# A change to a kernel

A Trainium2 kernel in raw Bass. Each change is traced through the code before it is run; then its result is given, and at the end why.

## The inputs

From the reference program:

~~~python
D_MODEL = 1024
BATCH = 1
SEQ = 256
DEPTH = 2
CHUNK = 64
D_FF = 4096
LN_EPS = 1e-5
NORM_EPS = 1e-6
H_A = 4
DK_A = 128
DV_A = 128
CONV_K = 4
A_QK = H_A * DK_A
A_V = H_A * DV_A
H_B = 4
D_B = 128
B_PREV = 8
REL_CLIP = 128
B_W = H_B * D_B
H_C = 8
HKV_C = 2
G_C = H_C // HKV_C
D_C = 64
WINDOW = 128
C_PREV = WINDOW // CHUNK
C_Q = H_C * D_C
C_KV = HKV_C * D_C
N_BRANCH = 3
IN_SPLITS = (A_QK, A_QK, A_V, H_A, H_A, A_V, B_W, B_W, B_W, C_Q, C_KV, C_KV)
D_IN = sum(IN_SPLITS)
N_EVEN = (DEPTH + 1) // 2
N_ODD = DEPTH // 2
EPS = 1e-6
ROPE_THETA = 10000.0
D_FF_2 = -(-(8 * D_MODEL) // (3 * 256)) * 256
CONV_WIDTH = D_MODEL // 2
POOL_WIDTH = D_MODEL - CONV_WIDTH
POOL_WINDOWS = (2, 4, 8, 16)
POOL_GROUP = POOL_WIDTH // len(POOL_WINDOWS)
SHORT_CONV_K = 3
EVEN_IN = 3 * CONV_WIDTH + POOL_WIDTH
HEAD_DIM = 64
NSA_WIDTH = D_MODEL // 2
NSA_HEADS = NSA_WIDTH // HEAD_DIM
NSA_KV_GROUPS = 2
GROUP_SIZE = NSA_HEADS // NSA_KV_GROUPS
KV_WIDTH = NSA_KV_GROUPS * HEAD_DIM
def setup_inputs(seed=0):
    out = dict(first_inputs(seed))
    for name, value in second_inputs(seed + 1).items():
        if name != "x":
            out[name + "_2"] = value
    return out
def setup_inputs(seed=0):
    import zlib
    import numpy as np
    out = dict(_drawn_inputs(seed))
    spreads = {}
    factors = {'b_in': 8.0,
     'a_log': 3.249,
     'gdn_norm_g': 8.0,
     'rel_bias': 8.0,
     'sinks': 8.0,
     'b_gate': 8.0,
     'q_norm_2': 8.0,
     'k_norm_2': 8.0,
     'cmp_pos_2': 6.027,
     'conf_dw_b_2': 7.311,
     'conf_ln_g_2': 4.925,
     'conf_ln_b_2': 8.0}
    for name, (base, spread) in spreads.items():
        noise = np.random.default_rng([zlib.crc32(name.encode()), seed]).standard_normal(out[name].shape)
        drawn = base * np.exp(spread * noise) if base else spread * noise
        out[name] = jnp.asarray(drawn.astype(out[name].dtype))
    for name, factor in factors.items():
        out[name] = (out[name] * factor).astype(out[name].dtype)
    return out
~~~

## The kernel

This version passes the check below. Parts that the changes do not touch are left out, as marked.

~~~python
from contextlib import ExitStack
from itertools import product
import numpy as np
import concourse.bass as bass
from concourse import mybir
ALU = mybir.AluOpType
ACT = mybir.ActivationFunctionType
AX = mybir.AxisListType.X
F = mybir.dt.float32
R = mybir.dt.float32r
P = 128
T = 256
# ... lines 13 to 59 left out
    before = np.where((i >= 64) & (j < 64), -NEG, abs(P + i - j))
# ... lines 61 to 79 left out
HALVES = [slice(0, 64), slice(64, P)]
CROSSED = [(HALVES[0], HALVES[1]), (HALVES[1], HALVES[0])]
QUADRANTS = [(r, r) for r in HALVES] + CROSSED
def csl(g):
    return slice(g * 64, g * 64 + 64)
def tsl(t):
    return slice(t * P, t * P + P)
# ... lines 87 to 97 left out
    def up(self, *events, by=1):
        self.count += by
        for event in events:
            self.value[event] = self.count
        return self.handle, by
class Signals:
    COMPUTE = [
# ... lines 105 to 115 left out
        "odd_v", "odd_a", "odd_g",
# ... lines 117 to 142 left out
        self.slots, self.after = [slot], after
        self.h, self.l = self.hi_out, self.lo_out = [self.part(v) for v in slot]
    def place_mixed(self, slot, after, mixed):
        self.slots, self.after, self.mixed = self.slots + [slot], self.after + after, mixed
# ... lines 147 to 152 left out
class Tiles:
    def __init__(self, nc, a, ctx):
# ... lines 155 to 168 left out
        self.PS = ctx.enter_context(nc.psum_tensor("PS", [P, 8, 512], F))
# ... lines 170 to 175 left out
        def at(kb, name, shape, dt=F):
# ... lines 177 to 182 left out
            return tile[tuple(slice(None) for _ in shape)]
# ... lines 184 to 262 left out
    def odd_tiles(self, at):
# ... lines 264 to 280 left out
        self.VCB = at(29.5, "VCB", [P, 4, 2, 64])
# ... lines 282 to 348 left out
class Program:
# ... lines 350 to 352 left out
    def wait_ge(self, name, event):
        sig = self.s[name]
        value = sig.value[event] if self.counted else 0
        if self.passed.get(name, 0) < value:
            self.passed[name] = value
            self.e.wait_ge(sig.handle, value)
# ... lines 359 to 361 left out
    def nothing(self, *args):
        pass
    begin = prepare = load_x = load = mix = cut = vectors = turn = turn_split = load_gb = load_rg = store = stored = nothing
    rows_part = cols_part = kv_part = residual = residual_last = keep_stats = norm_stats = norm_apply = rms_stats = nothing
    seven_part = seven_mix = seven_split = seven_ends = nothing
    tile_part = half_sum = silu_sum = hidden_sum = hidden_split = silu_gate = hidden = rel_begin = value_b = key_query = query_c = kv_out = kv_swap = kv_swapped = nothing
    decays_begin = decays_exp = decays_log = decays = z_gate = z_inputs = conv_in = conv_first = conv_taps = conv_silu = nothing
    scores = scores_c = sinks = alibi = softmax_max = softmax_exp = softmax_end = att_scale = att_turn = att_turned = att_out = out_hi = out_lo = nothing
    gate_bias = gate = branch_out = branch_a_out = gate_a = nothing
    gate_sums = gate_summed = gd_diag = gd_factors = gd_rows = gd_decay = gd_turn = gd_keys = gd_values = gd_products = gd_lower = gd_attend = nothing
    gd_flip = gd_flipped = gd_base = level_mask = level_first = level_mid = level_second = level_add = nothing
    gd_apply = gd_applied = gd_state = gd_new = gd_out = gd_update = gd_sum = gd_norm = nothing
    even_begin = pooled = mixed = convolved = even_values = channels = even_part = nothing
    odd_begin = load_w1 = odd_kv = odd_win = rotate = rotate_norms = keys_out = windows = odd_gate = odd_up = clear_vcb = nothing
    conv_out = conv_shift = conv_weights = conv_taps4 = conv_sum = paired = odd_q = cmp_hidden = cmp_turn = cmp_out = features = keys_double = nothing
    cmp_norm = cmp_keys = cmp_scores = cmp_probs = cmp_probs_turn = odd_scores = odd_max = odd_scale = odd_turn = odd_out = nothing
    conf_turn = conf_norm = conf_back = nothing
class TensorProgram(Program):
# ... lines 380 to 403 left out
    def rows_part(self, u, k0, t, parts, x, first, last):
        k = self.k
        self.wait_ge("lo", u.n)
        for kk in range(u.nk):
# ... lines 408 to 410 left out
            for off, width, bks in parts:
                if st:
                    self.emptied(bks[t])
                cs = slice(off, off + width)
# ... lines 415 to 435 left out
    def seven_part(self, u, kt, hs, bks, qs, x, first, last):
# ... lines 437 to 444 left out
        left, right = slice(0, 256), slice(256, 512)
# ... lines 446 to 570 left out
    def gd_products(self, l, j0, j1, b):
# ... lines 572 to 575 left out
        for g in range(8):
            for c, r in enumerate(HALVES):
                cols = slice(P * (g // 4) + 64 * c, P * (g // 4) + 64 * c + 64)
# ... lines 579 to 684 left out
    def conv_taps4(self, j, p, b):
        k = self.k
        self.wait_ge("odd_g", ("dg", 2 * j + p // 4))
# ... lines 688 to 690 left out
        for q in range(4):
            r = slice(32 * q, 32 * q + 32)
# ... lines 693 to 697 left out
    def paired(self, n, b):
        k = self.k
        self.wait_ge(f"d_pair{2 * n}", "landed")
        self.wait_ge(f"d_pair{2 * n + 1}", "landed")
        self.emptied(b)
        for g in range(2):
            ins = self.e.transpose(k.PS[:, b.n, tsl(g)], k.PRS[:, n, g].rearrange("p b d -> p (b d)"), k.ident)
        ins.then_inc(*self.s["mm"].up(b.full))
# ... lines 706 to 723 left out
    def features(self, kind, t, b):
        k = self.k
        if kind == "k":
            self.wait_ge("odd_g", ("kd", t))
# ... lines 728 to 754 left out
    def cmp_scores(self, bks):
# ... lines 756 to 761 left out
        for n in range(8):
            for par, b in enumerate(bks):
                r = slice(64 * par, 64 * par + 64)
# ... lines 765 to 795 left out
    def odd_out(self, I, b):
# ... lines 797 to 801 left out
        self.wait_ge("odd_a", ("vcb", 3))
        parts = [(x, kt) for x in range(2) for kt in range(t + 1)] + [None]
        for part, n in ([(part, n) for part in parts for n in range(2)] if t else
                        [(part, n) for n in range(2) for part in parts]):
            h = I.hs[n]
            if part is None:
                self.wait_ge("odd_a", "ptc")
                v, p = k.VCB[:, h // 2, h // 4, :], k.PTC[:, 2 * t + h % 2, :]
# ... lines 810 to 827 left out
class ScalarProgram(Program):
# ... lines 829 to 837 left out
    def cut(self, u):
# ... lines 839 to 842 left out
        if u.seven:
            self.wait_ge("mix", (u.n, "t4"))
            self.e.activation(u.hi_out, raw, ACT.Copy).then_inc(*self.s["hi"].up((u.n, "w")))
            self.e.activation(u.h2, u.mixed.rearrange("p k n -> p (k n)"), ACT.Copy).then_inc(*self.s["hi"].up(u.n))
            return
        self.e.activation(u.hi_out, raw, ACT.Copy).then_inc(*self.s["hi"].up(u.n))
    def turn_split(self, b, hi, lo, event):
        n = hi.shape[1]
        self.wait_ge("mm", b.full)
        self.e.activation(hi, self.k.PS[:, b.n, 0:n * P].rearrange("p (k n) -> p k n", k=n),
                          ACT.Copy).then_inc(*self.s["turn_hi"].up(event))
# ... lines 854 to 877 left out
    def half_sum(self, f, seq, sl, n, part, j, b, free):
        self.wait_each(free)
        self.wait_ge("mm", b.full)
        self.e.activation(f[2 + part][:, n, j * T:j * T + T], self.k.PS[:, b.n, 0:T],
                          ACT.Copy).then_inc(*self.s["ffn_a"].up((seq, sl, n, part, j)))
# ... lines 883 to 885 left out
    def hidden_split(self, f, seq, sl, n, event):
        kt = 4 * sl + 2 * n
        self.wait_ge("ffn_v", (seq, sl, n))
        self.e.activation(f[0][:, kt:kt + 2, :], f[3][:, n, :].rearrange("p (k n) -> p k n", k=2),
                          ACT.Copy).then_inc(*self.s["turn_hi"].up(event))
    def seven_split(self, f, hs, seq, sl, n, event):
        self.wait_ge("ffn_v", (seq, sl, n, "s4"))
        w = hs[0].shape[1]
        self.e.activation(hs[0], f[2][:, n, 0:w * P].rearrange("p (k n) -> p k n", k=w), ACT.Copy).then_inc(*self.s["turn_hi"].up(event))
    def seven_ends(self, seq, half, qs, q, scale, x_ready):
        self.wait_ge("mm", qs[0].full)
        self.e.activation(q, self.k.PS[:, qs[0].n, 0:256], ACT.Copy).then_inc(*self.s["ffn_a"].up((seq, "q1", half)))
# ... lines 898 to 911 left out
    def att_turned(self, A, b):
        n = len(A.blocks) * P
        self.wait_ge("mm", b.full)
        self.e.activation(A.pt[:, 0:n], self.k.PS[:, b.n, 0:n], ACT.Copy).then_inc(*self.s["att_a"].up((A.id, "pt")))
    def out_hi(self, event, b, nt, t0, t, hi, lo, rows=slice(0, P)):
        src = self.k.PS[rows, b.n, 0:nt * P].rearrange("p (k n) -> p k n", k=nt)
        self.wait_ge("mm", b.full)
        self.e.activation(hi[rows, t0:t0 + nt, tsl(t)], src, ACT.Copy).then_inc(*self.s["turn_hi"].up(event))
# ... lines 920 to 939 left out
    def conv_first(self, l, j):
        k = self.k
        self.wait_ge("proj_a", (l, "q", j))
        self.e.activation(k.QX[:, j, :], k.QP[:, j, 3:259], ACT.Copy,
# ... lines 944 to 963 left out
    def gd_flipped(self, l, n, to, b):
        k = self.k
        self.wait_ge("mm", b.full)
        self.e.activation(k.WF[to], k.PS[:, b.n, :], ACT.Copy).then_inc(*self.s["gdn_a"].up((l, to)))
    def level_mid(self, l, n, b, bx):
        k = self.k
        self.wait_ge("mm", b.full)
        self.e.activation(k.WF["PW"][:, 0:256], k.PS[:, b.n, 0:256], ACT.Copy)
        for r, to in CROSSED:
            ins = self.e.activation(k.WF["PW"][r, 256:512], k.PS[to, bx.n, 256:512], ACT.Copy)
        ins.then_inc(*self.s["gdn_a"].up((l, "pw", n)))
    def gd_applied(self, l, ub, wb):
        k = self.k
        for t in range(2):
            self.wait_ge("mm", ub[t].full)
            self.e.activation(k.W["UU"][:, 4 * t:4 * t + 4, :], k.PS[:, ub[t].n, :].rearrange("p (h n) -> p h n", h=4),
                              ACT.Copy).then_inc(*self.s["gdn_a"].up((l, "uu", t)))
        for c in range(2):
            self.wait_ge("mm", wb[c].full)
            self.e.activation(k.W["WT"][:, c], k.PS[:, wb[c].n, :].rearrange("p (g n) -> p g n", g=8),
                              ACT.Copy).then_inc(*self.s["gdn_a"].up((l, "wt", c)))
# ... lines 985 to 1006 left out
    def mixed(self, g, b):
        k = self.k
        self.wait_ge("mm", b.full)
        self.e.activation(k.YTH[:, 4 + g, :], k.PS[:, b.n, 0:T], ACT.Copy,
                          scale=k.vec["pool_scale"][:, g:g + 1]).then_inc(*self.s["even_a"].up(("yh", 4 + g)))
    def even_values(self, t, b):
        k = self.k
        self.wait_ge("mm", b.full)
        self.e.activation(k.RV[:, t, :], k.PS[:, b.n, :], ACT.Copy).then_inc(*self.s["even_a"].up(("rv", t)))
    def channels(self, t, b):
        k = self.k
        self.wait_ge("mm", b.full)
        self.wait_ge("even_g", "vp_pad")
        self.e.activation(k.VP[:, :, 16 + t * P:16 + t * P + P], k.PS[:, b.n, :].rearrange("p (k n) -> p k n", k=4),
                          ACT.Copy).then_inc(*self.s["even_a"].up(("vp", t)))
    def even_part(self, part, j, b):
        k = self.k
        if part == 1:
            self.wait_ge("mm", b.full)
            self.e.activation(k.CG[:, j, :], k.PS[:, b.n, 0:T], ACT.Copy).then_inc(*self.s["even_a"].up(("cg", j)))
        if part == 0:
            self.wait_ge("even_v", ("y", j))
            self.e.activation(k.YTH[:, j, :], k.YC[:, j, :], ACT.Copy).then_inc(*self.s["even_a"].up(("yh", j)))
    def odd_kv(self, t, b):
        k = self.k
        pv = k.PS[:, b.n, :].rearrange("p (x g d) -> p x g d", x=4, d=64)
        self.wait_ge("mm", b.full)
        self.e.activation(k.RT[t][:, 12:14, :], pv[:, 0], ACT.Copy)
        self.e.activation(k.VV[:, 2, t, :], k.PS[:, b.n, 128:256], ACT.Copy)
        self.e.activation(k.RT[t][:, 8:10, :], pv[:, 2], ACT.Copy)
        self.e.activation(k.VV[:, 0, t, :], k.PS[:, b.n, 384:512], ACT.Copy).then_inc(*self.s["odd_a"].up(("kv", t)))
    def odd_win(self, t, b):
        k = self.k
        self.wait_ge("mm", b.full)
        self.e.activation(k.RT[t][:, 10:12, :], k.PS[:, b.n, 0:128].rearrange("p (g d) -> p g d", d=64), ACT.Copy)
        self.e.activation(k.VV[:, 1, t, :], k.PS[:, b.n, 128:256], ACT.Copy)
        self.e.activation(k.SX[:, 256 + 24 * t:280 + 24 * t], k.PS[:, b.n, 256:280],
                          ACT.Sigmoid).then_inc(*self.s["odd_a"].up(("win", t), ("vv", t)))
    def rotate_norms(self, kind, h0, h1):
        k = self.k
        ms = k.MS[:, 0:24].rearrange("p (t h) -> p t h", t=2)[:, :, h0:h1]
        for t in range(2):
            self.wait_ge("odd_a", ("win", t) if kind == "k" else ("rq", t))
            self.e.activation(k.RO[t][:, h0:h1, :], k.RT[t][:, h0:h1, :],
                              ACT.Square).then_inc(*self.s["odd_a"].up(("rsq", kind, t)))
        self.wait_ge("odd_v", ("rsum", kind, 1))
        self.wait_ge("const_v", "eps")
        self.e.activation(ms, ms, ACT.Sqrt, bias=k.eps[1e-6], scale=1.0 / 64).then_inc(*self.s["odd_a"].up(("rroot", kind)))
    def odd_gate(self, j, b):
        k = self.k
        self.wait_ge("mm", b.full)
        self.e.activation(k.SGC[:, j, :], k.PS[:, b.n, 0:T], ACT.Tanh, scale=0.5).then_inc(*self.s["odd_a"].up(("sg", j)))
    def conv_sum(self, j0, b):
        k = self.k
        self.wait_ge("mm", b.full)
        self.wait_ge("vec", 2)
        for j in (j0, j0 + 1):
            self.e.activation(k.ZA[:, j, :], k.PS[:, b.n, j % 2 * T:j % 2 * T + T], ACT.Identity, scale=0.5,
                              bias=k.vec["conf_b"][:, j:j + 1]).then_inc(*self.s["odd_a"].up(("za", j)))
    def odd_q(self, t, b):
        k = self.k
        self.wait_ge("mm", b.full)
        self.e.activation(k.RT[t][:, 0:8, :], k.PS[:, b.n, :].rearrange("p (h d) -> p h d", d=64),
                          ACT.Copy).then_inc(*self.s["odd_a"].up(("rq", t)))
    def cmp_hidden(self, b):
        k = self.k
        self.wait_ge("mm", b.full)
        self.e.activation(k.G1, k.PS[:, b.n, 0:256], ACT.Gelu_apprx_tanh).then_inc(*self.s["odd_a"].up("g1"))
    def cmp_turn(self, b):
        k = self.k
        self.wait_ge("mm", b.full)
        for m in range(2):
            self.e.activation(k.GH[:, m], k.PS[:, b.n, tsl(m)].rearrange("p (g i) -> p g i", g=4)
                              .unsqueeze(2).to_broadcast([P, 4, 4, 32]), ACT.Copy).then_inc(*self.s["odd_a"].up(("gh", m)))
    def features(self, kind, t, b):
        k = self.k
        dst = k.KTT if kind == "k" else k.QTT
        self.wait_ge("mm", b.full)
        self.e.activation(dst[:, :, tsl(t)], k.PS[:, b.n, :].rearrange("p (k n) -> p k n", k=4),
                          ACT.Copy).then_inc(*self.s["odd_a"].up(("qkt", kind, t)))
# ... lines 1087 to 1103 stand in the diff
        self.e.activation(k.KCT, k.PS[:, b.n, 0:256].rearrange("p (g n) -> p g n", g=2)[:, :, 0:32],
                          ACT.Copy).then_inc(*self.s["odd_a"].up("kct"))
    def cmp_scores(self, bks):
        k = self.k
        self.wait_ge("odd_v", "cdiff")
        self.e.activation(k.PCM, k.PCM, ACT.Exp, scale=0.125).then_inc(*self.s["odd_a"].up("cexp"))
    def cmp_probs_turn(self, b):
        k = self.k
        self.wait_ge("mm", b.full)
        self.e.activation(k.PTC, k.PS[:, b.n, :].rearrange("p (m n) -> p m n", m=4), ACT.Copy).then_inc(*self.s["odd_a"].up("ptc"))
    def odd_turn(self, I, i, blocks, b):
        k = self.k
        c0 = i * 512
        self.wait_ge("mm", b.full)
        self.e.activation(I.pt[:, c0:c0 + 512], k.PS[:, b.n, :], ACT.Copy).then_inc(*self.s["odd_a"].up((I.id, "pt", i)))
    def conf_norm(self, t):
        k = self.k
        o = 44 + 8 * t
        self.wait_ge("odd_v", ("aggr", t))
        self.wait_ge("const_v", "eps")
        self.e.activation(k.ST[:, o:o + 1], k.ST[:, o + 7:o + 8], ACT.Sqrt, bias=k.eps[1e-6],
                          scale=1.0).then_inc(*self.s["odd_a"].up(("croot", t)))
    def conf_back(self, t, b):
        k = self.k
        self.wait_ge("mm", b.full)
        for j in range(4):
            ins = self.e.activation(k.ZS[:, j, tsl(t)], k.PS[:, b.n, tsl(j)], ACT.Silu,
                                    bias=k.vec["conf_lb"][:, j:j + 1], scale=k.vec["conf_lg"][:, j:j + 1])
        ins.then_inc(*self.s["odd_a"].up(("zs", t)))
        self.wait_ge("odd_a", ("zs", t))
        self.e.activation(k.OTH[:, 4:8, tsl(t)], k.ZS[:, :, tsl(t)], ACT.Copy).then_inc(*self.s["turn_hi"].up(("conf", t)))
class VectorProgram(Program):
    def begin(self):
        k = self.k
        self.e.memset(k.ST[:, 60:61], 1e-5)
        self.e.memset(k.ST[:, 62:63], 4e-5)
        self.e.memset(k.ST[:, 61:62], 1e-6).then_inc(*self.s["const_v"].up("eps"))
    def mix(self, u, mixed, free):
        k = self.k
        raw = u.raw(k)
        b11, b12, b21, b22 = [raw[:, m, c] for m in range(2) for c in (slice(0, 256), slice(256, 512))]
        t2, t3, t4 = [mixed[:, m, :] for m in range(3)]
        self.wait_ge(u.landed, u.n)
        self.wait_each(free)
        up = self.s["mix"].up
        self.e.tensor_tensor(t3, b22, b12, ALU.subtract).then_inc(*up((u.n, "t3")))
        self.wait_ge("mix", (u.n, "t3"))
        self.e.tensor_tensor(b12, b12, b11, ALU.subtract).then_inc(*up((u.n, "t1")))
        self.wait_ge("mix", (u.n, "t1"))
        self.e.tensor_tensor(t2, b22, b12, ALU.subtract).then_inc(*up((u.n, "t2")))
        self.wait_ge("mix", (u.n, "t2"))
        self.e.tensor_tensor(t4, b21, t2, ALU.subtract).then_inc(*up((u.n, "t4")))
    def cut(self, u):
        raw = u.raw(self.k)
        if u.seven:
            self.wait_ge("hi", (u.n, "w"))
            self.e.tensor_tensor(u.lo_out, raw, u.hi_out.bitcast(F), ALU.subtract).then_inc(*self.s["lo"].up((u.n, "w")))
            self.wait_ge("hi", u.n)
            self.wait_ge("mix", (u.n, "t4"))
            self.e.tensor_tensor(u.l2, u.mixed.rearrange("p k n -> p (k n)"), u.h2.bitcast(F),
                                 ALU.subtract).then_inc(*self.s["lo"].up(u.n))
            return
        self.wait_ge("hi", u.n)
        self.e.tensor_tensor(u.lo_out, raw, u.hi_out.bitcast(F), ALU.subtract).then_inc(*self.s["lo"].up(u.n))
    def vectors(self, g, b):
        k = self.k
        r, c0 = k.staged[g]
        self.wait_ge("mm", b.full)
        self.e.tensor_copy(k.VEC[:, c0:c0 + r], k.PS[:, b.n, 0:r]).then_inc(*self.s["vec"].up(g))
    def turn_split(self, b, hi, lo, event):
        n = hi.shape[1]
        self.wait_ge("turn_hi", event)
        self.e.tensor_tensor(lo, self.k.PS[:, b.n, 0:n * P].rearrange("p (k n) -> p k n", k=n), hi.bitcast(F),
                             ALU.subtract).then_inc(*self.s["turn_lo"].up(event))
    def residual(self, seq, half, t, b, scale, x_ready):
        k = self.k
        xs = k.X[:, t, half * 512:half * 512 + 512]
        self.wait_ge("mm", b.full)
        self.wait_each(x_ready)
        self.e.scalar_tensor_tensor(out=xs, in0=xs, scalar=scale, in1=k.PS[:, b.n, :], op0=ALU.mult,
# ... lines 1184 to 1203 left out
    def norm_apply(self, seq, t, gb):
# ... lines 1205 to 1208 left out
        for half in range(2):
            hs = slice(half * 512, half * 512 + 512)
# ... lines 1211 to 1220 left out
    def rms_stats(self, seq, t, rg, x_half):
# ... lines 1222 to 1227 left out
        for half in range(2):
            hs = slice(half * 512, half * 512 + 512)
# ... lines 1230 to 1247 left out
        up = self.s["ffn_v"].up
# ... lines 1249 to 1264 left out
        up = self.s["ffn_v"].up
# ... lines 1266 to 1368 left out
    def out_lo(self, event, b, nt, t0, t, hi, lo, rows=slice(0, P)):
# ... lines 1370 to 1375 left out
        up = self.s["gdn_v"].up
# ... lines 1377 to 1389 left out
        up = self.s["gdn_v"].up
# ... lines 1391 to 1402 left out
        up = self.s["gdn_v"].up
# ... lines 1404 to 1443 left out
        up = self.s["gdn_v"].up
# ... lines 1445 to 1468 left out
    def gd_keys(self, l, t, b):
        k = self.k
        g4 = slice(4 * t, 4 * t + 4)
# ... lines 1472 to 1477 left out
    def gd_values(self, l, t, b):
        k = self.k
        g4 = slice(4 * t, 4 * t + 4)
# ... lines 1481 to 1543 left out
    def gd_sum(self, l, t, ba, bb):
# ... lines 1545 to 1547 left out
        r = slice(0, P) if t else HALVES[1]
# ... lines 1549 to 1555 left out
    def gd_norm(self, l, t):
        k = self.k
        up = self.s["gdn_v"].up
        g4 = slice(4 * t, 4 * t + 4)
# ... lines 1560 to 1586 left out
    def gate_a(self, l, half, t, b):
        k = self.k
        hs = slice(half * 512, half * 512 + 512)
# ... lines 1590 to 1593 left out
    def branch_a_out(self, l, half, t, b):
        k = self.k
        hs = slice(half * 512, half * 512 + 512)
# ... lines 1597 to 1660 left out
    def rotate_norms(self, kind, h0, h1):
        k = self.k
        up = self.s["odd_v"].up
# ... lines 1664 to 1673 left out
        self.wait_ge("odd_g", "nw")
# ... lines 1675 to 1678 left out
    def rotate(self, kind, t, h0, h1):
        k = self.k
        up = self.s["odd_v"].up
        cos = heads(k.CO[:, C_COS + 32 * t:C_COS + 32 * t + 32], h1 - h0)
        sin = heads(k.CO[:, C_SIN + 32 * t:C_SIN + 32 * t + 32], h1 - h0)
        x1, x2 = k.RT[t][:, h0:h1, 0:32], k.RT[t][:, h0:h1, 32:64]
        y1, y2 = k.RO[t][:, h0:h1, 0:32], k.RO[t][:, h0:h1, 32:64]
        if kind == "c":
            self.wait_ge("odd_a", ("kv", t))
        else:
            self.wait_ge("odd_v", ("rn", kind, t))
        self.wait_ge("d_const", "landed")
        self.e.tensor_tensor(y1, x1, cos, ALU.mult).then_inc(*up(("y1", kind, t)))
        self.e.tensor_tensor(y2, x2, cos, ALU.mult).then_inc(*up(("y2", kind, t)))
        if t:
            self.wait_ge("odd_v", ("ro", kind, 0))
        self.e.tensor_tensor(k.TM[0][:, h0:h1], x2, sin, ALU.mult).then_inc(*up(("ta", kind, t)))
        self.e.tensor_tensor(k.TM[1][:, h0:h1], x1, sin, ALU.mult).then_inc(*up(("tb", kind, t)))
        self.wait_ge("odd_v", ("ta", kind, t))
        self.e.tensor_tensor(y1, y1, k.TM[0][:, h0:h1], ALU.subtract).then_inc(*up(("y1s", kind, t)))
        self.wait_ge("odd_v", ("tb", kind, t))
        self.e.tensor_tensor(y2, y2, k.TM[1][:, h0:h1], ALU.add).then_inc(*up(("ro", kind, t)))
    def odd_up(self, j, b):
# ... lines 1702 to 1704 left out
        self.wait_ge("odd_g", "zc_pad")
        self.e.scalar_tensor_tensor(out=k.ZC[:, j, 30:30 + T], in0=k.SGC[:, j, :], scalar=1.0, in1=k.PS[:, b.n, 0:T],
                                    op0=ALU.add, op1=ALU.mult).then_inc(*self.s["odd_v"].up(("zc", j)))
    def paired(self, n, b):
        k = self.k
        base_ = k.PS[:, b.n, 0:256]
        src = bass.AP(base_.tensor, base_.offset, [list(base_.ap[0]), [1, 16], [P, 2], [8, 15]])
        po = k.vec["cmp_pos"][:, 16 * n:16 * n + 16].unsqueeze(2).unsqueeze(3).to_broadcast([P, 16, 2, 15])
        self.wait_ge("mm", b.full)
        self.wait_ge("odd_g", ("fb0", n))
        self.e.tensor_tensor(k.FB[n][:, :, :, 0:15], src, po, ALU.add).then_inc(*self.s["odd_v"].up(("fb", n)))
    def cmp_norm(self, b):
        k = self.k
        up = self.s["odd_v"].up
        kr = k.PS[:, b.n, 0:128].rearrange("p (g d) -> p g d", g=2)
        ms, kn = k.MS[:, 24:26], k.KCN[:, :, 0, :]
        self.wait_ge("odd_a", "ksq")
# ... lines 1722 to 1725 left out
        self.e.tensor_tensor(kn, kr, over(ms, 64), ALU.mult).then_inc(*up("kn0"))
        self.wait_ge("odd_v", "kn0")
# ... lines 1728 to 1733 left out
        up = self.s["odd_v"].up
# ... lines 1735 to 1748 left out
        up = self.s["odd_v"].up
# ... lines 1750 to 1783 left out
    def odd_scale(self, I):
        k = self.k
        h0 = I.hs[0]
        for A in I.views:
            self.wait_ge("att_a", (A.id, "exp"))
        self.e.reciprocal(I.rc, I.sum).then_inc(*self.s["odd_v"].up((I.id, "rec")))
        self.wait_ge("odd_v", (I.id, "rec"))
        rc = I.rc.rearrange("p (a b) -> p a b", b=2)
        if I.t:
            self.e.tensor_tensor(rc, rc, k.GA[:, 1, h0:h0 + 2, 1:3], ALU.mult).then_inc(*self.s["odd_v"].up((I.id, "rc")))
        else:
            for x in range(2):
                ins = self.e.tensor_tensor(rc[:, x, :], rc[:, x, :], k.GA[:, 0, h0:h0 + 3:2, 1 + x], ALU.mult)
            ins.then_inc(*self.s["odd_v"].up((I.id, "rc")))
        self.wait_ge("odd_v", (I.id, "rc"))
        for i, A in enumerate(I.views):
            self.e.tensor_tensor(A.pv, A.pv, over(A.rc, I.nk), ALU.mult).then_inc(*self.s["odd_v"].up((I.id, "p", i)))
# ... lines 1801 to 1805 left out
        up = self.s["odd_v"].up
# ... lines 1807 to 1820 left out
class GpsimdProgram(Program):
    def begin(self):
        k = self.k
        self.e.memset(k.STG[2][96:128, :], 0.0).then_inc(*self.s["odd_g"].up("last_tap"))
        for n, (g, dst, src) in enumerate(k.stage_loads):
            self.wait_ge("hi", 11 + n // 2)
            if g == 2:
                self.wait_ge("odd_g", "last_tap")
# ... lines 1829 to 1923 left out
    def odd_begin(self):
# ... lines 1925 to 1930 left out
        self.e.tensor_copy(k.NW[:, 10:12, :], heads(kn[:, 64:128], 2)).then_inc(*self.s["odd_g"].up("nw"))
    def odd_win(self, t, b):
        k = self.k
        if t == 0:
            self.wait_ge("odd_a", ("kv", 1))
            self.e.memset(k.ZC[:, :, 0:30], 0.0)
            self.e.memset(k.ZC[:, :, 30 + T:], 0.0).then_inc(*self.s["odd_g"].up("zc_pad"))
# ... lines 1938 to 1947 left out
    def windows(self):
# ... lines 1949 to 1956 left out
        for n in range(2):
            self.e.memset(k.FB[n], 0.0).then_inc(*self.s["odd_g"].up(("fb0", n)))
    def keys_double(self):
        k = self.k
        for t in range(2):
            self.wait_ge("odd_v", ("ro", "k", t))
            self.e.tensor_copy(k.KD2[:, t], k.RO[t][:, 8:12, :].unsqueeze(2).to_broadcast([P, 4, 2, 64])).then_inc(
                *self.s["odd_g"].up(("kd", t)))
    def clear_vcb(self):
        self.wait_ge("mm", "hidden")
        self.e.memset(self.k.VCB, 0.0).then_inc(*self.s["odd_g"].up("vcb0"))
    def conv_out(self, half):
        k = self.k
        self.wait_ge("odd_v", ("zc", 2 * half + 1))
        self.wait_ge("odd_g", "zc_pad")
# ... lines 1972 to 1982 left out
    def conv_weights(self, n):
# ... lines 1984 to 1993 left out
        ins.then_inc(*self.s["odd_g"].up(("dg", n)))
class SyncProgram(Program):
    def load_x(self, t, half):
        hs = slice(512 * half, 512 * half + 512)
# ... lines 1998 to 2014 left out
class Item:
# ... lines 2016 to 2023 left out
    def rows(self, h):
        return slice(64 * (h % 2), 64 * (h % 2) + 64)
# ... lines 2026 to 2037 left out
class Walk:
# ... lines 2039 to 2127 left out
    def drop(self, b, *events):
        self.banks.append((b.n, list(events)))
# ... lines 2130 to 2703 left out
                more = not (t and c)
                b = self.bank() if more else None
                bb = self.bank() if c else None
                e.gd_out(l, t, c, bb, b)
                if more:
                    e.gd_update(l, t, c, b)
                    self.drop(b, ("gdn_v", (l, "state", 2 * t + c)))
                    fill(2)
            e.gd_sum(l, t, ba, bb)
            self.drop(ba, ("gdn_v", (l, "of", t)))
            self.drop(bb, ("gdn_v", (l, "o", t)))
        e.gd_norm(l, 1)
        ot[0] = self.turn_hl(lambda i: k.WF["O0"][:, tsl(i)], 4, 0, *k.OH["a"], 0, [[("gdn_v", (l, "gated", 0))]])
        fill(4)
        ot[1] = self.turn_hl(lambda i: k.WF["O1"][:, tsl(i)], 4, 1, *k.OH["a"], 0, [[("gdn_v", (l, "gated", 1))]])
    def mixer_even(self):
        k, e = self.k, self.e
        w = self.a["w_in_even_2"][0]
        e.even_begin(self.x_done[0] + self.x_done[1])
        todo = []
        def channels(t):
            b = self.bank()
            e.channels(t, b)
            self.drop(b, ("even_a", ("vp", t)))
        def mixed(g):
            b = self.bank()
            e.mixed(g, b)
            self.drop(b, ("even_v", ("yl", 4 + g)))
        bks = [self.bank(), self.bank()]
        run(self.rows(w, 8, 1536, [(0, 512, bks)], self.x, first_n=4))
        for t in range(2):
            e.even_values(t, bks[t])
            self.drop(bks[t], ("even_a", ("rv", t)))
        todo += [lambda: channels(0), lambda: channels(1)]
        for j in range(4):
            todo.append(lambda j=j: e.pooled(j))
            if j:
                todo.append(lambda j=j: mixed(j - 1))
        todo.append(lambda: mixed(3))
        for part in (1, 2, 0):
            bks = [self.bank() for _ in range(4)]
            for _ in self.cols(w, 512 * part, 4, bks, self.x):
                for _ in range(2):
                    if todo:
                        todo.pop(0)()
            for j in range(4):
                e.even_part(part, j, bks[j])
                self.drop(bks[j], (("even_v", ("y", j)), ("even_a", ("cg", j)), ("even_v", ("cv", j)))[part])
                if part == 2:
                    todo.append(lambda j=j: e.convolved(j))
        y = Operand(k.YTH, k.YTL, lambda kt, t: [("even_v", ("yl", kt))])
        run(self.out_rows(self.a["w_out_even_2"][0], 8, y, 1.0, None, [4, 6, 0, 2]))
    def mixer_odd(self):
        k, e = self.k, self.e
        w = self.a["w_in_odd_2"][0]
        parts = [(n, c) for n in range(2) for c in range(4)]
        x_done = self.x_done[0] + self.x_done[1]
        def load_w1():
            if parts:
                e.load_w1(*parts.pop(0), x_done)
        self.end_slots()
        for _ in range(2):
            load_w1()
        e.odd_begin()
        def project(c0, wd, first_n=2):
            bks = [self.bank(), self.bank()]
            run(self.rows(w, 8, c0, [(0, wd, bks)], self.x, first_n=first_n))
            return bks
        bks = project(512, 512, 4)
        for t in range(2):
            e.odd_kv(t, bks[t])
            self.drop(bks[t], ("odd_a", ("kv", t)))
        for _ in range(3):
            load_w1()
        for t in range(2):
            e.rotate("c", t, 12, 14)
            e.keys_out(t)
        load_w1()
        bks = project(1024, 280)
        for t in range(2):
# ... lines 2784 to 2795 stand in the diff
            self.drop(b, ("odd_v", ("fb", n)))
        def features(kind, t):
            b = self.bank()
            e.features(kind, t, b)
            self.drop(b, ("odd_a", ("qkt", kind, t)))
        def hidden():
            b = self.bank()
            e.cmp_hidden(b)
            self.drop(b, ("odd_a", "g1"))
            e.prepare(ACT.Sqrt)
        def hidden_turn():
            b = self.bank()
            e.cmp_turn(b)
            self.drop(b, ("odd_a", ("gh", 1)))
        def compressed_rows():
            b = self.bank()
# ... lines 2812 to 2824 stand in the diff
            e.odd_q(t, bks[t])
            self.drop(bks[t], ("odd_a", ("rq", t)))
        e.rotate_norms("q", 0, 8)
        bks = [self.bank() for _ in range(4)]
        beside = [lambda: e.rotate("q", 0, 0, 8), lambda: e.rotate("q", 1, 0, 8), hidden,
                  lambda: (e.clear_vcb(), features("k", 0), features("k", 1)), hidden_turn, lambda: features("q", 0),
                  compressed_rows, e.nothing]
        for _ in self.cols(w, 1816, 4, bks, self.x, steps=2):
            beside.pop(0)()
        features("q", 1)
        compressed_keys()
        for j in range(4):
            e.odd_gate(j, bks[j])
            self.drop(bks[j], ("odd_a", ("sg", j)))
        for n in range(2):
            e.conv_weights(n)
        turned, done = set(), {0: [], 1: []}
        later = {"q1": False}
        def compressed():
            bks = [self.bank(), self.bank()]
            e.cmp_scores(bks)
            for b in bks:
                self.drop(b, ("odd_v", "cs"))
            yield
            yield
            e.cmp_probs()
# ... lines 2851 to 2856 stand in the diff
            yield
        def item(n, t, hs):
            while any(ROOM[m] == ROOM[n] and m not in turned for m in range(n)) or ROOM[n] and not later["q1"]:
                yield
            I = Item(k, n, t, hs)
            bb = [self.bank() for _ in range(t + 1)]
            e.odd_scores(I, bb)
            I.views = []
            for i, b in enumerate(bb):
                nh = 2 if t else 4
                A = Attention((I.id, i), t, list(range(nh)), I.nk,
                              I.pv[:, :, i] if t else I.pv.rearrange("p x h n -> p (x h) n"), I.at[i], 0.125)
                A.soft, A.soft_ready = k.PS[:, b.n, :].rearrange("p (h n) -> p h n", h=nh), [("mm", b.full)]
                I.views.append(A)
            yield
            e.odd_max(I, bb)
            yield
            for i, A in enumerate(I.views):
                e.softmax_exp(A)
# ... lines 2876 to 2883 stand in the diff
            for i in range(len(I.views)):
                b = self.bank()
                blocks = [(x, i, kt) for x in range(2) for kt in range(2)] if t else [(x, h, 0) for x in range(2) for h in range(2)]
                e.odd_turn(I, i, blocks, b)
                self.drop(b, ("odd_a", (I.id, "pt", i)))
            turned.add(n)
            if n == 5:
                self.load_rg(self.a["norm_ffn_2"][1:2, :], 88.25, [("odd_a", (("odd", 4), "pt", 1))])
            yield
            yield
            b = self.bank()
            e.odd_out(I, b)
            turned.add(("out", n))
            yield
            for half in (e.out_hi, e.out_lo):
                half(I.id, b, 1 if t else 2, hs[0] // 2, t, k.OTH, k.OTL, slice(0, P) if t else I.rows(hs[0]))
            self.drop(b, ("turn_lo", I.id))
            done[t].append(("turn_lo", I.id))
            yield
        def convolve():
            for j in range(4):
                if j % 2 == 0:
                    b = self.bank()
                for p in range(8):
                    e.conv_taps4(j, p, b)
                    if p % 4 == 3 and 2 * j + p // 4 + 2 < 8:
                        e.conv_weights(2 * j + p // 4 + 2)
                    if p == 7 and j % 2:
                        e.conv_sum(j - 1, b)
                        self.drop(b, ("odd_a", ("za", j)))
                    yield
        def conformer(t):
            b = self.bank()
            e.conf_turn(t, b)
            e.conf_norm(t)
            self.drop(b, ("odd_v", ("zn", t)))
            yield
            yield
            b = self.bank()
            e.conf_back(t, b)
            self.drop(b, ("odd_a", ("zs", t)))
            yield
        def upper():
            for half in range(2):
                bks = [self.bank(), self.bank()]
                for n, _ in enumerate(self.cols(w, 1304 + 256 * half, 2, bks, self.x)):
                    if n == 3:
                        for j in range(2):
                            e.odd_up(2 * half + j, bks[j])
                            self.drop(bks[j], ("odd_v", ("zc", 2 * half + j)))
                        e.conv_out(half)
                        e.conv_shift(half)
                    yield
        y = self.out_odd(Operand(k.OTH, k.OTL, lambda kt, t: done[t] if kt < 4 else [("turn_lo", ("conf", t))]))
        items = [item(n, t, hs) for n, (t, hs) in enumerate(
            [(0, [0, 2]), (0, [4, 6]), (0, [1, 3]), (0, [5, 7]), (1, [0, 1]), (1, [2, 3]), (1, [4, 5]), (1, [6, 7])])]
        gens = [(1, items[0]), (1, compressed()), (2, items[1]), (2, items[2]), (3, items[3]), (3, items[4]), (3, items[5]),
                (3, items[6]), (3, items[7])]
        up, conv, live, tick, ticks = upper(), convolve(), [], 0, 0
        outs = 0
        while gens or live or conv:
            while gens and tick >= gens[0][0]:
                tick = 0 if gens[0][0] else tick
                live.append(gens.pop(0)[1])
            tick += 1
            ticks += 1
            if ticks == 4:
                later["q1"] = True
            live = [g for g in live if next(g, self) is not self]
            if up:
                if next(up, self) is self:
                    up = None
            elif conv:
                for _ in range(2):
                    if conv and next(conv, self) is self:
                        conv = None
                        live += [conformer(0), conformer(1)]
            elif outs < 4 and len(done[0]) == 4 or outs < 8 and len(done[1]) == 4:
                outs += 1
                next(y)
# ... lines 2964 to 3100 left out
~~~

## The check

Each version is built for the chip and then run in the instruction-level simulator with its race detector on. The run must end, and the outputs must be finite and agree with the reference within bounds. A version can fail by a data race, a semaphore race, a deadlock, NaN or inf, wrong values, a read of memory that it has not written, or a refusal by the build. The simulator fills memory that was never written with NaN and refuses most reads of bytes that still belong to an earlier tile. The race detector takes semaphore waits and drains, with what follows from them, as order. Queue order serves between TensorE's matmuls and transposes, except in the row-tile case below; on another engine it does not order a compute instruction's write after an earlier compute instruction's read, whatever the distance. It also counts as data races, when nothing orders them, two engines on one PSUM bank and 32-partition quadrant, reads included; two matmuls from different row tiles of one tiling mode into one bank and quadrant; and two Pool instructions in which different Q7 cores both read or both write the same 16 partitions, the cores being counted from each operand's start partition. A wait on an engine's compute instruction covers its earlier compute instructions. Most reads of SBUF or PSUM bytes last written under another tensor's name are refused, padding included.

## Change 1, to the kernel above

~~~diff
--- before.py
+++ after.py
@@ -1087,17 +1087,17 @@
     def cmp_out(self, b):
         k = self.k
         self.wait_ge("mm", b.full)
-        self.wait_ge("odd_g", "vcb0")
-        for i in range(4):
-            r = slice(32 * i, 32 * i + 32)
-            self.e.activation(k.VCB[r, i], k.PS[r, b.n, 128:256].rearrange("p (g d) -> p g d", g=2),
-                              ACT.Copy).then_inc(*self.s["odd_a"].up(("vcb", i)))
         kr = k.PS[:, b.n, 0:128].rearrange("p (g d) -> p g d", g=2)
         ms = k.MS[:, 24:26]
         self.e.activation(k.KCN[:, :, 0, :], kr, ACT.Square).then_inc(*self.s["odd_a"].up("ksq"))
         self.wait_ge("odd_v", "ksum")
         self.wait_ge("const_v", "eps")
         self.e.activation(ms, ms, ACT.Sqrt, bias=k.eps[1e-6], scale=1.0 / 64).then_inc(*self.s["odd_a"].up("kroot"))
+        self.wait_ge("odd_g", "vcb0")
+        for i in range(4):
+            r = slice(32 * i, 32 * i + 32)
+            self.e.activation(k.VCB[r, i], k.PS[r, b.n, 128:256].rearrange("p (g d) -> p g d", g=2),
+                              ACT.Copy).then_inc(*self.s["odd_a"].up(("vcb", i)))
     def cmp_keys(self, b):
         k = self.k
         self.wait_ge("mm", b.full)
@@ -2784,12 +2784,13 @@
             e.odd_win(t, bks[t])
             self.drop(bks[t], ("odd_a", ("win", t)))
         e.rotate_norms("k", 8, 12)
-        for t in range(2):
-            e.rotate("k", t, 8, 12)
         e.windows()
         for _ in range(2):
             load_w1()
-        e.keys_double()
+        def rotated_keys(t):
+            e.rotate("k", t, 8, 12)
+            if t:
+                e.keys_double()
         def paired(n):
             b = self.bank()
             e.paired(n, b)
@@ -2812,13 +2813,14 @@
             e.cmp_out(b)
             e.cmp_norm(b)
             e.prepare(ACT.Tanh)
-            self.drop(b, ("odd_a", "ksq"), ("odd_v", "kn0"))
+            self.drop(b, ("odd_a", ("vcb", 3)), ("odd_v", "kn0"))
         def compressed_keys():
             b = self.bank()
             e.cmp_keys(b)
             self.drop(b, ("odd_a", "kct"))
         bks = [self.bank(), self.bank()]
-        beside = [e.nothing] * 6 + [lambda: paired(0), lambda: paired(1)]
+        beside = [e.nothing, lambda: rotated_keys(0), e.nothing, lambda: rotated_keys(1), e.nothing, e.nothing,
+                  lambda: paired(0), lambda: paired(1)]
         for _ in self.rows(w, 8, 0, [(0, 512, bks)], self.x):
             beside.pop(0)()
         for t in range(2):
@@ -2851,6 +2853,7 @@
             yield
             while not later["q1"]:
                 yield
+            yield
             b = self.bank()
             e.cmp_probs_turn(b)
             self.drop(b, ("odd_a", "ptc"))
@@ -2876,8 +2879,8 @@
                 self.drop(bb[i], ("att_a", (A.id, "exp")))
             if n == 7:
                 e.prepare(ACT.Sqrt)
+            e.odd_scale(I)
             yield
-            e.odd_scale(I)
             yield
             while n >= 2 and ("out", n - 2) not in turned:
                 yield
~~~

### Trace

1. The hunks.
   - Scalar `cmp_out`: the four `VCB` copies and their `vcb0` wait move behind `ksq`, `ksum` and `kroot`. They touch PSUM bank b, `VCB` and `odd_a`.
   - Walk: rotation of the k heads and `keys_double` become `rotated_keys(t)`, called between steps of the q projection. They touch `RO`, `TM`, `KD2`, `odd_v` and `odd_g`.
   - `compressed_rows`: the bank is dropped on `("vcb", 3)` and `kn0` instead of `ksq` and `kn0`.
   - `beside`: eight entries, rotations at indices 1 and 3.
   - `compressed`: one more `yield` before `cmp_probs_turn`.
   - `item`: `odd_scale` one yield earlier.

2. Scalar order in `cmp_out`. Before, after the wait on `mm`, came `vcb` 0 to 3, then `ksq`, then the root. If the count is c on entry, `ksq` was c+5 and `kroot` c+6. Now `ksq` is c+1, `kroot` c+2 and `vcb` 0..3 are c+3 to c+6. `value[event] = self.count` follows the new order, so the numbers stay consistent with the issue order. No increment comes from a second engine, and no stale count remains.

3. Which accesses to bank b stand beside the moved copies? `kr` is `k.PS[:, b.n, 0:128]`. Scalar reads it in the Square. Vector reads the same expression in `cmp_norm`: `self.e.tensor_tensor(kn, kr, over(ms, 64), ALU.mult).then_inc(*up("kn0"))`. The copies read `k.PS[r, b.n, 128:256]` for r = 0:32, 32:64, 64:96, 96:128. The columns differ, but bank b and all four quadrants are shared.

4. What ordered the two before? Vector waits `self.wait_ge("odd_a", "ksq")`, formerly c+5. That wait covered copies c+1 to c+4, so Scalar had finished with the bank before `kn0`.

5. What orders them now? Vector's `ksq` wait is c+1, before any copy. The next need is the root, c+2, because `over(ms, 64)` takes the normalised `MS[:, 24:26]`. That also precedes every copy. In the other direction, Scalar's waits before the copies are, after the one on `mm`, `ksum`, `eps` and `vcb0`. `ksum` precedes the root and hence `kn0`; `vcb0` is a Pool memset released by `("mm", "hidden")`. No wait on `kn0` is printed in Scalar's `cmp_out`, which is shown whole.
   Lines 1722 to 1725 of `cmp_norm` are left out. They are unchanged, and they must hold the sum and the root's follow-up; a wait on `("vcb", 3)` there would have been superfluous, since the `ksq` wait already covered it.

6. By hand in time: Scalar ends the root at c+2 and starts copy 0. Vector sees c+2, finishes `ms`, then reads bank b for `kn0`. Scalar is issuing four PSUM reads over quadrants 0 to 3 meanwhile. The Trainium skill's PSUM page states that a ScalarE read beside a VectorE read on one bank and quadrant raises `PSUM_COLLISION`, even at disjoint columns. The check counts this pair as a data race whether or not the timings meet.

7. Does the new drop help? `self.drop(b, ("odd_a", ("vcb", 3)), ("odd_v", "kn0"))` holds back only the bank's next user. It covers both readers for reuse, but puts nothing between them. The reader `odd_out` waits `("vcb", 3)`, which is still incremented, and `vcb0` still precedes the writes.

8. Rotations: `rows` over 8 steps pops `beside` eight times; rotation 0 at the second, rotation 1 at the fourth. `rotate("k", 1)` waits `("ro", "k", 0)`, already issued. `keys_double` waits both `ro` events and is issued at the fourth step; `features("k", t)` comes in the later projection and waits `("kd", t)`. `windows` is left out, so its body cannot be judged; its printed `FB` memsets still precede `paired`.

9. Could the added yield put `odd_out` ahead of `cmp_probs_turn` on TensorE, which would wait on `ptc` for ever? Item 0 steps first in iteration 2: scores 2, max 3, exp and scale 4, turn 6, out 8. `compressed` starts in iteration 3: scores 3, probs 5, new yield 6, turn 7. `later["q1"]` is true from iteration 4. Seven precedes eight, so that order holds.

10. `odd_scale` issued earlier waits `(A.id, "exp")` for each view. Those exps are issued in the same step, after `odd_max` one step before. Vector then waits on Scalar, which needs only earlier Vector work; no cycle arises.

11. Weighing: the other hunks show no fault on the printed lines. The Scalar copies of `VCB` against Vector's `kn0` read of bank b are unordered on every schedule, unless an unseen line waits on `vcb`. The forecast is a PSUM bank conflict reported by the race detector.

Verdict before the run: it fails with a data race (chance of passing: 4 in 100).

### Result

The version failed with a data race.

~~~text
PsumBankConflict: PSUM bank conflict (core 0): DVE READ(PS) and the earlier Activation READ(PS) both use PSUM bank 1, partitions 0-31, and nothing orders them: the earlier instruction is Activation instruction #1510 and engine DVE is only synchronized with Activation instructions through #1509.
Prior Instruction I-5239 : ACT Activation wait:S[s_odd_g]>=8 out=[dt.float32@VCB_195_set:[[512, 32], [1, 128]]] in=[dt.float32@PS_set+640:[[4096, 32], [1, 128]], 0, 1, 0] func=ActivationFunctionType.Copy  update:S[s_odd_a]++1
Current Instruction I-10051 : DVE TensorTensor wait:S[s_odd_v]>=54 out=[dt.float32@KCN_204_set:[[256, 128], [128, 2], [1, 64]]] in=[dt.float32@PS_set+512:[[4096, 128], [1, 128]], dt.float32@SX_76_set+328:[[512, 128], [1, 2], [0, 64]]] op=AluOpType.mult  update:S[s_odd_v]++1
~~~

## Trying a fix

Step 5 found this. Activation #1510, `PS_set+640`, is copy `("vcb", 0)`; the DVE read at `PS_set+512`, also bank 1, produces `kn0`. DVE is synchronized only through #1509, matching `kroot`. All four copies need a wait on `kn0`; undoing their move is unnecessary.

~~~diff
--- before.py
+++ after.py
@@ -1094,4 +1094,5 @@
         self.wait_ge("const_v", "eps")
         self.e.activation(ms, ms, ACT.Sqrt, bias=k.eps[1e-6], scale=1.0 / 64).then_inc(*self.s["odd_a"].up("kroot"))
+        self.wait_ge("odd_v", "kn0")
         self.wait_ge("odd_g", "vcb0")
         for i in range(4):
~~~

The wait puts Vector's last printed read of the bank before all four copies, while Square and root stay ahead. `kn0` needs only `ksq` and the root, both issued before the wait, so no cycle shows unless a left-out line of `cmp_norm` waits on `vcb`. The event counts do not change, and the drop still covers both readers. The remaining risk is a fault in the moved rotations or the added yield that this race hid. Chance of passing: 90 in 100.

The patched version passed the check.

The pass confirms that waiting on `kn0` orders the four copies behind Vector's read, without the cycle that the forecast left open over left-out lines of `cmp_norm`. It is a cure: both reads of one bank need an order, and the change's order stays. The rotations, the yield and `odd_scale` passed only together; the patched version was not run on a chip.

## Why change 1 failed

Formerly the copies came before `ksq`, so Vector's `ksq` wait covered them.

The deciding rule, that two engines may not share a bank and quadrant unordered, reads included, is in the check's description and on the PSUM page of the Trainium skill. A chip would be harmed whenever the reads overlap in time, and the colliding reads mostly get wrong data; this kernel was not run on one.

The trace in hindsight. Steps 3 to 6 decided it: same bank and quadrants, Vector's waits ending at the root, and no `kn0` wait in Scalar's `cmp_out`.

Step 5 leaned on unseen lines 1722 to 1725; the message settles that they hold no wait on a `VCB` copy. Step 8 assumed eight yields from the left-out `rows` and left `windows` open. Step 9 assumed that `ROOM`, not printed, lets item 0 start at once; a later start would only put `odd_out` later. The patched version keeps these changes, and its pass shows that the check finds no fault in the rotations, the added yield or the earlier `odd_scale` as they stand together.

To carry over. When PSUM reads or writes move behind a signal that another engine waits on, recount which of them that wait still covers. For those it no longer covers, look for an order, direct or through other waits, behind the other engine's access to the same bank and quadrant, disjoint columns included. Making the bank's release wait on both readers orders only the next user behind them, not the two readers against each other.
